# A change to a kernel

A Trainium2 kernel in Tile for eight cores. Each change is traced through the code before it is run; then its result is given, and at the end why.

## The inputs

From the reference program:

~~~python
D_MODEL = 1024
BATCH = 1
SEQ = 512
DEPTH = 1
GRID_W = 64
HEAD_DIM = 64
N_Q_HEADS = 8
N_KV_HEADS = 2
Q_PER_KV = N_Q_HEADS // N_KV_HEADS
ATTN_WIDTH = N_Q_HEADS * HEAD_DIM
KV_WIDTH = N_KV_HEADS * HEAD_DIM
Q_BLOCK = 128
ROPE_THETA = 10000.0
AXIAL_DIM = HEAD_DIM // 2
SSD_D_INNER = D_MODEL
SSD_HEADDIM = 64
SSD_HEADS = SSD_D_INNER // SSD_HEADDIM
SSD_GROUPS = 2
SSD_HEADS_PER_GROUP = SSD_HEADS // SSD_GROUPS
SSD_STATE = 128
CONV_K = 5
CHUNK = 128
CONV_CH = SSD_D_INNER + 2 * SSD_GROUPS * SSD_STATE
N_BRANCH = 2
D_FF = ((8 * D_MODEL // 3 + 255) // 256) * 256
EPS = 1e-6
IN_SPLITS = (ATTN_WIDTH, KV_WIDTH, KV_WIDTH, SSD_D_INNER, CONV_CH, 2 * SSD_HEADS, N_BRANCH * D_MODEL)
D_IN_PROJ = sum(IN_SPLITS)
kernel_name = "hybrid_gqa_ssd_gated_sandwich_block"
_drawn_inputs = setup_float32
def setup_float32(seed: int = 0) -> dict:
    key = jax.random.key(0)
    ks = jax.random.split(key, 24)
    L = DEPTH
    nrm = lambda k, shape, fan_in: jax.random.normal(k, shape, jnp.float32) * fan_in ** -0.5
    gain = lambda k, shape: 1.0 + 0.05 * jax.random.normal(k, shape, jnp.float32)
    dt0 = jnp.exp(jax.random.uniform(ks[6], (2, L, SSD_HEADS), jnp.float32, math.log(1e-3), math.log(1e-1)))
    dt_bias = dt0 + jnp.log(-jnp.expm1(-dt0))
    a_log = jnp.log(jax.random.uniform(ks[7], (2, L, SSD_HEADS), jnp.float32, 1.0, 16.0))
    return {
        "x": jax.random.normal(ks[0], (BATCH, SEQ, D_MODEL), jnp.float32),
        "w_in": nrm(ks[1], (L, D_MODEL, D_IN_PROJ), D_MODEL),
        "q_norm": gain(ks[2], (L, HEAD_DIM)),
        "k_norm": gain(ks[3], (L, HEAD_DIM)),
        "conv_w": nrm(ks[4], (L, CONV_K, CONV_CH), CONV_K),
        "conv_b": 0.02 * jax.random.normal(ks[5], (L, CONV_CH), jnp.float32),
        "dt_bias_f": dt_bias[0],
        "dt_bias_b": dt_bias[1],
        "a_log_f": a_log[0],
        "a_log_b": a_log[1],
        "d_skip": 1.0 + 0.1 * jax.random.normal(ks[8], (L, SSD_HEADS), jnp.float32),
        "ssd_norm": gain(ks[9], (L, SSD_D_INNER)),
        "w_attn_proj": nrm(ks[10], (L, ATTN_WIDTH, D_MODEL), ATTN_WIDTH),
        "w_ssd_proj": nrm(ks[11], (L, SSD_D_INNER, D_MODEL), SSD_D_INNER),
        "w_out": nrm(ks[12], (L, D_MODEL, D_MODEL), D_MODEL),
        "norm1_pre": gain(ks[13], (L, D_MODEL)),
        "norm1_post": gain(ks[14], (L, D_MODEL)),
        "norm2_pre": gain(ks[15], (L, D_MODEL)),
        "norm2_post": gain(ks[16], (L, D_MODEL)),
        "w_gate_up": nrm(ks[17], (L, D_MODEL, 2 * D_FF), D_MODEL),
        "w_down": nrm(ks[18], (L, D_FF, D_MODEL), D_FF),
    }
def setup_float32(seed=0):
    import zlib
    import numpy as np
    out = dict(_drawn_inputs(seed))
    spreads = {}
    factors = {'q_norm': 8.0, 'k_norm': 8.0, 'conv_b': 2.845}
    for name, (base, spread) in spreads.items():
        noise = np.random.default_rng([zlib.crc32(name.encode()), seed]).standard_normal(out[name].shape)
        drawn = base * np.exp(spread * noise) if base else spread * noise
        out[name] = __import__('jax').numpy.asarray(drawn.astype(out[name].dtype))
    for name, factor in factors.items():
        out[name] = (out[name] * factor).astype(out[name].dtype)
    return out
def setup_inputs():
    return {k: jnp.asarray(v).astype(jnp.bfloat16) for k, v in setup_float32(0).items()}
~~~

## The kernel

This version passes the check below. Parts that the changes do not touch are left out, as marked.

~~~python
from contextlib import ExitStack
import numpy as np
import ml_dtypes
import concourse.bass as bass
from concourse import mybir
F32 = mybir.dt.float32
BF = mybir.dt.bfloat16
ALU = mybir.AluOpType
ACT = mybir.ActivationFunctionType
AX = mybir.AxisListType
GROUPS = [list(range(8))]
EPS = 1e-6
def input_shard_spec():
    return {}
def _consts():
    p = np.arange(128)
    mf = (p[:, None] <= p[None, :]).astype(float)
    mb = (p[:, None] >= p[None, :]).astype(float)
    sel = np.zeros((128, 4, 128))
    for h in range(4):
        sel[h * 3:h * 3 + 3, h, :] = 1.0
    inv = 10000.0 ** (-np.arange(0, 32, 2, dtype=np.float32) / 32)
    ang = np.zeros((128, 4, 2, 16), np.float32)
    for b in range(4):
        t = b * 128 + p
        ang[:, b, 0] = (t // 64).astype(np.float32)[:, None] * inv
        ang[:, b, 1] = (t % 64).astype(np.float32)[:, None] * inv
    cb = np.concatenate([np.eye(128), np.ones((128, 128)), mf, mb, 1e30 * (1 - mf), 1e30 * (1 - mb),
                         sel.reshape(128, 512)], axis=1)
    cf = np.concatenate([np.cos(ang).reshape(128, 128), np.sin(ang).reshape(128, 128)], axis=1).astype(np.float32)
    return cb.astype(ml_dtypes.bfloat16), cf
def kernel(tc, ins, outs):
    nc = tc.nc
    pe, dve, act, pool, sp = nc.tensor, nc.vector, nc.scalar, nc.gpsimd, nc.sync
    cb_np, cf_np = _consts()
    cb_d = nc.inline_tensor(cb_np, name="const_bf")
# ... lines 37 to 42 left out
    with (ExitStack() as stack, tc.sbuf_pool(name="sb", bufs=1) as sb, tc.psum_pool(name="ps", bufs=8) as ps,
          tc.manual_schedule(engines={mybir.EngineType.Activation, mybir.EngineType.PE,
                                      mybir.EngineType.DVE, mybir.EngineType.Pool})):
        def T(shape, dt, name, tag=None):
            return sb.tile(shape, dt, name=name, tag=tag or name)
        def P(shape=(128, 512), dt=F32, tag="bank"):
            return ps.tile(list(shape), dt, name=tag, tag=tag, bufs=6 if tag == "bank" else 2)
        def A():
            return P(tag="acc")
        rga = T([128, 8, 64], BF, "rga")
        rgs = T([128, 8, 64], BF, "rgs")
        ry = T([128, 8, 64], BF, "ry")
# ... lines 55 to 58 left out
        rout = [T([128, 8, 256], BF, f"rout{j}") for j in range(2)]
        shared = [rga, rgs, ry, ra] + hall + rpart + rout + rbc
        def tmp(name):
            return sb.tile([128, 512], F32, name=name, tag="tmp", bufs=4)
        zero = T([128, 512], BF, "zero")
        dve.memset(zero[:], 0.0)
        def warm(n):
            b = P()
            for _ in range(n):
                pe.matmul(b[:], lhsT=zero[:, 0:128], rhs=zero[:], start=True, stop=True)
# ... lines 69 to 77 left out
        cf = T([128, 256], F32, "cf")
        pool.dma_start(out=cb[:, 0:256], in_=cb_d[:, 0:256])
        gqk = T([128, 2, 64], BF, "gqk")
        pool.dma_start(out=gqk[:, 0, :], in_=ins["q_norm"][0].partition_broadcast(128))
        pool.dma_start(out=gqk[:, 1, :], in_=ins["k_norm"][0].partition_broadcast(128))
        pool.dma_start(out=cf[:], in_=cf_d[:, :])
        p4 = T([128, 2, 4], BF, "p4")
        for j, nm in ((1, "a_log"), (0, "dt_bias")):
            for k, d in enumerate(["f", "b"]):
                pool.dma_start(out=p4[:, j, 2 * k:2 * k + 2],
                               in_=ins[f"{nm}_{d}"][0, bass.ds(pid * 2, 2)].partition_broadcast(128))
        cw, cbias = ins["conv_w"][0], ins["conv_b"]
# ... lines 90 to 93 left out
        for h in range(2):
            pool.dma_start(out=dsk[h * 64:(h + 1) * 64, :],
                           in_=ins["d_skip"][0, bass.ds(pid * 2 + h, 1)].partition_broadcast(64))
        def wcols(tile, dst, off, n, eng=sp):
            eng.dma_start(out=tile[:, :, dst:dst + n],
                          in_=w_in[:, bass.ds(off, n)].rearrange("(k p) c -> p k c", p=128))
        wt = T([128, 8, 196], BF, "wt")
        wx = T([128, 8, 128], BF, "wx")
        wBC = T([128, 8, 512], BF, "wBC")
        wz = T([128, 8, 128], BF, "wz")
        wga = T([128, 8, 128], BF, "wga")
        wgs = T([128, 8, 128], BF, "wgs")
        sp.dma_start(out=pr[32:37, :], in_=cw[:, bass.ds(pid * 128, 128)])
        sp.dma_start(out=pr[37:38, :], in_=cbias[:, bass.ds(pid * 128, 128)])
# ... lines 108 to 115 left out
        for j, nm in enumerate(["norm1_post", "norm2_pre", "norm2_post", "ssd_norm"]):
            sp.dma_start(out=prn[8 * j:8 * j + 8, :], in_=ins[nm][0].rearrange("(a b) -> a b", b=128))
        wcols(wz, 0, 768 + pid * 128, 128)
        wcols(wga, 0, 3360 + pid * 128, 128)
        wcols(wgs, 0, 4384 + pid * 128, 128)
        wap = T([128, 8, 512], BF, "wap")
        wsp = T([128, 8, 1024], BF, "wsp")
# ... lines 123 to 126 left out
        xo = T([64, 1024], BF, "xo")
        def load_proj():
            for j in range(2):
                act.dma_start(out=wap[64 * j:64 * j + 64], in_=ins["w_attn_proj"][0][:, 512 * j:512 * j + 512]
                              .rearrange("(k p) c -> p k c", p=64))
            act.dma_start(out=xo[:], in_=x[bass.ds(pid * 64, 64), :])
            act.dma_start(out=wsp[:], in_=ins["w_ssd_proj"][0].rearrange("(k p) c -> p k c", p=128))
            act.dma_start(out=wo[:], in_=ins["w_out"][0].rearrange("(k p) c -> p k c", p=128))
        def load_ffn():
            wgu = ins["w_gate_up"][0]
            act.dma_start(out=wg[:], in_=wgu[:, bass.ds(pid * 352, 352)].rearrange("(k p) c -> p k c", p=128))
            act.dma_start(out=wu[:], in_=wgu[:, bass.ds(2816 + pid * 352, 352)].rearrange("(k p) c -> p k c", p=128))
            wdn = ins["w_down"][0]
            act.dma_start(out=wd[:, 0:2, :],
                          in_=wdn[bass.ds(pid * 352, 256), :].rearrange("(k p) c -> p k c", p=128))
            act.dma_start(out=wd[0:96, 2, :], in_=wdn[bass.ds(pid * 352 + 256, 96), :])
            for h in range(2):
                act.dma_start(out=gpost[64 * h:64 * h + 64, :],
                              in_=ins["norm2_post"][0][512 * h:512 * h + 512].partition_broadcast(64))
        gpost = T([128, 512], BF, "gpost")
        ident, ones, triF, triB, bigF, bigB = (cb[:, i * 128:(i + 1) * 128] for i in range(6))
        sel = cb[0:12, 768:1280].rearrange("p (h m) -> p h m", h=4)
        cosv, sinv = (cf[:, 128 * i:128 + 128 * i].rearrange("p (b a i) -> p b a i", b=4, a=2)
                      for i in range(2))
        epst = T([128, 1], F32, "epst")
        dve.memset(epst[:], EPS)
        LNEXP, SILU, EXP = "natural_log_exp_and_others", "silu_and_others", "exp_and_others"
        def rsqrt(dst, src, scale, n):
            v = sb.tile([128, 64], F32, name="rsq", tag="rsq", bufs=4)
            act.activation(v[:, 0:n], src, ACT.Ln, scale=scale, bias=epst[:])
            act.activation(dst, v[:, 0:n], ACT.Exp, scale=-0.5)
        gq = T([128, 2, 64], F32, "gq")
        pool.tensor_scalar(gq[:, 0, :], gqk[:, 0, :], 0.125, None, ALU.mult)
        pool.tensor_copy(gq[:, 1, :], gqk[:, 1, :])
        cosg = T([128, 4, 2, 64], F32, "cosg")
        sing = T([128, 4, 2, 64], F32, "sing")
        for j in range(2):
            cv, sv = (t[:, :, j, :].rearrange("p b (a h i) -> p b a h i", a=2, h=2) for t in (cosg, sing))
            gv = gq[:, j, :].rearrange("p (a h i) -> p a h i", a=2, h=2)
            for h in range(2):
                gb = [gv[:, :, q, :].unsqueeze(1).broadcast_to([128, 4, 2, 16]) for q in range(2)]
                pool.tensor_tensor(cv[:, :, :, h, :], cosv, gb[h], ALU.mult)
                pool.tensor_tensor(sv[:, :, :, h, :], sinv, gb[1 - h], ALU.mult)
        ea = T([128, 4], F32, "ea")
        ssq = T([128, 4, 2], F32, "ssq")
# ... lines 172 to 175 left out
        def squares(t):
            scr = tmp("scr")[:].bitcast(BF)
            act.activation(scr[:, 0:512], xs[t][:, 0:512], ACT.Square, accum_out=ssq[:, t, 0:1])
            dve.scalar_tensor_tensor(scr[:, 512:1024], xs[t][:, 512:1024], 1.0, xs[t][:, 512:1024],
                                     ALU.mult, ALU.mult, accum_out=ssq[:, t, 1:2])
        def scales(p):
            q = slice(2 * p, 2 * p + 2)
            dve.tensor_tensor(sst[:, q], ssq[:, q, 0], ssq[:, q, 1], ALU.add)
            rsqrt(rst[:, q], sst[:, q], 1.0 / 1024, 2)
        def diags(p):
            for t in (2 * p, 2 * p + 1):
                dve.tensor_scalar(drs[:, t, :], ident, rst[:, t:t + 1], None, ALU.mult)
        squares(0)
        squares(1)
# ... lines 190 to 193 left out
        tp2 = P((128, 40), BF)
        pe.transpose(tp2[:, 0:8], pr[0:8, :], ident[0:8, 0:8])
        dve.tensor_copy(g1[:], tp2[:, 0:8])
        xT = T([128, 8, 516], BF, "xT")
# ... lines 198 to 200 left out
        def xbank(p, k):
            return xb[4 * p + k // 2][:, (k % 2) * 256:(k % 2) * 256 + 256]
        def flip_x(p):
            for k in range(8):
                for t in range(2):
                    pe.matmul(xbank(p, k)[:, t * 128:(t + 1) * 128], lhsT=xs[2 * p + t][:, k * 128:(k + 1) * 128],
                              rhs=drs[:, 2 * p + t, :], start=True, stop=True)
        def evac_x(p, ks):
            n = slice(256 * p + 2, 256 * p + 258)
            for k in ks:
                if k % 4 < 2:
                    dve.tensor_scalar(xT[:, k, n], xbank(p, k), g1[:, k:k + 1], None, ALU.mult)
                else:
                    act.activation(xT[:, k, n], xbank(p, k), ACT.Copy, scale=g1[:, k:k + 1])
        flip_x(0)
        for _ in range(4):
# ... lines 217 to 222 left out
        flip_x(1)
        prT = T([128, 32], F32, "prT")
        tpp = tp2[:, 8:40]
        pe.transpose(tpp, pr[32:64, :], ident[32:64, 32:64])
        dve.tensor_scalar(prT[:], tpp, 0.5, None, ALU.mult)
        diagbc = T([128, 20, 128], BF, "diagbc")
        for t in range(5):
            pool.tensor_tensor(diagbc[:, 4 * t:4 * t + 4, :], ident.unsqueeze(1).broadcast_to([128, 4, 128]),
                               prT[:, 6 + 4 * t:10 + 4 * t].unsqueeze(2).broadcast_to([128, 4, 128]), ALU.mult)
        evac_x(1, range(8))
        xh = T([128, 8, 68], BF, "xh")
        dve.tensor_copy(xh[:], xT[:, :, bass.ds(pid * 64, 68)])
        act.activation(ea[:], p4[:, 1, :], ACT.Exp)
        dskf = T([128, 1], F32, "dskf")
        v1 = T([128, 4, 64], BF, "v1")
        dtr = T([128, 4, 4], F32, "dtr")
        stk = T([128, 4, 384], BF, "stk")
        qb = []
        for hb in range(2):
            bk = P()
            v = bk[:, 0:392].rearrange("p (b c) -> p b c", b=2)
            for b in range(2):
                n = (2 * hb + b) * 128 + 2
                for k in range(8):
                    pe.matmul(v[:, b, :], lhsT=xT[:, k, n:n + 128], rhs=wt[:, k, :], start=(k == 0), stop=(k == 7))
            qb.append(v)
        cc = stack.enter_context(tc.collective(replica_groups=GROUPS, shared_outs=[t[:] for t in shared], sems=16))
        A2A = "R P S F -> S P R F"
        H = []
        for hb in range(2):
            v = qb[hb]
            bs = slice(2 * hb, 2 * hb + 2)
            sq = T([128, 2, 2, 64], F32, f"sq{hb}")
            qkv = v[:, :, 0:128].rearrange("p b (j d) -> p b j d", j=2)
            act.activation(sq[:], qkv, ACT.Square)
            t1 = T([128, 2, 2, 64], F32, f"qc{hb}")
            t2 = T([128, 2, 128], F32, f"qs{hb}")
            dve.tensor_tensor(dtr[:, bs, :], v[:, :, 192:196], p4[:, 0:1, :].broadcast_to([128, 2, 4]), ALU.add)
            dve.tensor_tensor(t1[:], qkv, cosg[:, bs], ALU.mult)
            rv, ov, gv = (t.rearrange("p b (a h i) -> p b a h i", a=4, h=2)
                          for t in (v[:, :, 0:128], t2[:], sing[:, bs].rearrange("p b j d -> p b (j d)")))
            for h in range(2):
                dve.tensor_tensor(ov[:, :, :, h, :], rv[:, :, :, 1 - h, :], gv[:, :, :, h, :], ALU.mult)
            ss = T([128, 2, 2], F32, f"ss{hb}")
            dve.tensor_reduce(ss[:], sq[:], AX.X, ALU.add)
            H.append((bs, ss, t1, t2, ov))
        def proj(w, b=None):
            b = b or P()
            for k in range(8):
                pe.matmul(b[:], lhsT=w[:, k, :], rhs=xT[:, k, 2:514], start=(k == 0), stop=(k == 7))
            return b
        bcp = P((128, 272))
        bcv = bcp[:].rearrange("p (c f) -> p c f", c=4)
        for c in range(4):
            for k in range(8):
                pe.matmul(bcv[:, 2 * (c % 2) + c // 2, :], lhsT=wBC[:, k, c * 128:(c + 1) * 128], rhs=xh[:, k, :],
                          start=(k == 0), stop=(k == 7))
        dt = T([128, 4, 4], F32, "dt")
        dta = T([128, 4, 4], F32, "dta")
        lndt = T([128, 4, 4], F32, "lndt")
        adt = T([128, 4, 4], F32, "adt")
        def rstd(hb):
            rs = T([128, 2, 2], F32, f"rs{hb}")
            rsqrt(rs[:].rearrange("p b j -> p (b j)"), H[hb][1][:].rearrange("p b j -> p (b j)"), 1.0 / 64, 4)
            return rs
        def combine(hb):
            bs, ss, t1, t2, ov = H[hb]
            for h in range(2):
                dve.tensor_tensor(ov[:, :, :, h, :], t1[:].rearrange("p b j (a h i) -> p b (j a) h i", a=2, h=2)[:, :, :, h, :],
                                  ov[:, :, :, h, :], ALU.subtract if h == 0 else ALU.add)
        R_ = [rstd(0)]
        act.activation(dta[:], dtr[:], ACT.Abs)
        act.activation(dta[:], dta[:], ACT.Exp, scale=-1.0)
        act.activation(dta[:], dta[:], ACT.Ln, bias=1.0)
        combine(0)
        dve.scalar_tensor_tensor(dt[:], dtr[:], 0.0, dta[:], ALU.max, ALU.add)
        dve.tensor_scalar(lndt[:], dt[:], 1e-37, None, ALU.max)
        R_.append(rstd(1))
        act.activation(lndt[:], lndt[:], ACT.Ln)
        act.preload_act_table_set(EXP)
        ubc = T([128, 4, 68], BF, "ubc")
        dve.tensor_copy(ubc[:], bcv)
        cbc = P((128, 256))
        ccv = cbc[:].rearrange("p (c f) -> p c f", c=4)
        for c in range(4):
            for t in range(5):
                d = 2 * (c % 2) + c // 2
                pe.matmul(ccv[:, d, :], lhsT=diagbc[:, 4 * t + c, :], rhs=ubc[:, d, t:t + 64],
                          start=(t == 0), stop=(t == 4))
        def split3(eng, src, nm):
            a3 = T([128, 4, 4, 3], BF, nm)
            r = [src] + [T([128, 4, 4], F32, f"{nm}r{i}") for i in range(2)]
            for i in range(3):
                eng.tensor_copy(a3[:, :, :, i], r[i][:])
                if i < 2:
                    eng.tensor_tensor(r[i + 1][:], r[i][:], a3[:, :, :, i], ALU.subtract)
            return a3
        pool.tensor_tensor(adt[:], dt[:], ea[:].unsqueeze(1).broadcast_to([128, 4, 4]), ALU.mult)
        d3 = split3(pool, adt, "d3")
        combine(1)
        def qk_hi(hb):
            bs, ss, t1, t2, ov = H[hb]
            qf = T([128, 2, 2, 64], F32, f"qf{hb}")
            dve.tensor_tensor(qf[:], t2[:].rearrange("p b (j d) -> p b j d", j=2),
                              R_[hb][:].unsqueeze(3).broadcast_to([128, 2, 2, 64]), ALU.mult)
            sv = stk[:, bs, :].rearrange("p b (j c d) -> p b j c d", j=3, c=2)
            return sv, qf
        def hi_copies(sv, qf):
            act.activation(sv[:, :, 0:3:2, 0, :], qf[:], ACT.Copy)
            act.activation(sv[:, :, 0, 1, :], qf[:, :, 0, :], ACT.Copy)
        def qk_lo(sv, qf):
            dve.tensor_tensor(sv[:, :, 1, :, :], qf[:, :, 0:1, :].broadcast_to([128, 2, 2, 64]), sv[:, :, 0, :, :],
                              ALU.subtract)
            dve.tensor_tensor(sv[:, :, 2, 1, :], qf[:, :, 1, :], sv[:, :, 2, 0, :], ALU.subtract)
        Q = [qk_hi(0)]
        tbc = T([128, 4, 64], F32, "tbc")
        thbc = T([128, 4, 64], F32, "thbc")
        dve.tensor_tensor(tbc[:].rearrange("p (g j) f -> p g j f", g=2), ccv.rearrange("p (g j) f -> p g j f", g=2),
                          prT[:, 26:30].rearrange("p (j g) -> p g j", g=2).unsqueeze(3).broadcast_to([128, 2, 2, 64]),
                          ALU.add)
        act.activation(thbc[:], tbc[:], ACT.Tanh)
        Q.append(qk_hi(1))
        sbc = T([128, 8, 2, 64], BF, "sbc")
        sb4 = sbc[:].rearrange("p (g q) j f -> p g q (j f)", g=2)
        th_, t_ = (t[:].rearrange("p (g j) f -> p g (j f)", g=2) for t in (thbc, tbc))
        dve.scalar_tensor_tensor(sb4[:, :, 0, :], th_, 1.0, t_, ALU.add, ALU.mult)
        dve.tensor_copy(sb4[:, :, 1:4, :], sb4[:, :, 0:1, :].broadcast_to([128, 2, 3, 128]))
        inc = sum(cc.remote_dma_broadcast_einops(rbc[j][:], sbc[:, :, j, :], remote_sem=cc.sems[15], rearrange=A2A)
                  for j in range(2))
        cc.wait_inc(cc.sems[15], inc, acquire=[t[:] for t in rbc])
        for q in Q:
            hi_copies(*q)
        apos = T([128, 4, 4], F32, "apos")
        adts = T([128, 4, 4], F32, "adts")
        R = T([12, 512], BF, "R")
        abig = [T([128, 4, 128], F32, f"abig{c}", ["wx", "cosg", "sing", None][c]) for c in range(4)]
        def cumsums():
            cs = P()
            csv = cs[:, 0:48].rearrange("p (b h c) -> p b h c", b=4, h=4)
            for d, tri in ((0, triF), (1, triB)):
                h = slice(2 * d, 2 * d + 2)
                pe.matmul(csv[:, :, h, :], lhsT=tri, rhs=d3[:, :, h, :], start=True, stop=False)
                for j in range(1, 4) if d else range(3):
                    o_, n = (slice(0, j), j) if d else (slice(j + 1, 4), 3 - j)
                    pe.matmul(csv[:, o_, h, :], lhsT=ones, rhs=d3[:, j:j + 1, h, :].broadcast_to([128, n, 2, 3]),
                              start=False, stop=(j == 2 + d))
            dve.tensor_reduce(apos[:], csv, AX.X, ALU.add)
            pool.tensor_tensor(adts[:], apos[:], lndt[:], ALU.add)
            a3 = split3(pool, apos, "a3")
            return a3
        ux = T([128, 516], BF, "ux")
        pool.memset(ux[:, 0:2], 0.0)
        pool.memset(ux[:, 514:516], 0.0)
        bx = proj(wx)
        a3 = cumsums()
        for q in Q:
            qk_lo(*q)
        act.activation(ux[:, 2:514], bx[:], ACT.Copy)
        load_proj()
        diag = T([128, 5, 128], BF, "diag")
        for j in range(5):
            dve.tensor_scalar(diag[:, j, :], ident, prT[:, j:j + 1], None, ALU.mult)
        for c in (2, 0, 3, 1):
            pool.tensor_tensor(abig[c][:], (bigB if c >= 2 else bigF).unsqueeze(1).broadcast_to([128, 4, 128]),
                               adts[:, :, c].unsqueeze(2).broadcast_to([128, 4, 128]), ALU.subtract)
        pool.tensor_copy(dskf[:], dsk[:])
        ddsk = T([128, 128], BF, "ddsk")
        pool.tensor_scalar(ddsk[:], ident, dskf[:], None, ALU.mult)
        id32 = T([128, 128], F32, "id32")
        pool.tensor_copy(id32[:], ident)
        fold = T([128, 128], F32, "fold")
        pool.tensor_copy(fold[:], ident)
        for h in range(2):
            q = slice(64 * h, 64 * h + 64)
            pool.tensor_copy(fold[q, 64 - 64 * h:128 - 64 * h], ident[q, q])
        qs = [P((128, 512), BF) for _ in range(3)]
        for b in range(4):
            n = slice(b * 128, b * 128 + 128)
            pe.transpose(qs[0][:, n], stk[:, b, 0:128], ident)
            pe.transpose(qs[1][:, n], stk[:, b, 256:384], ident)
            pe.transpose(qs[2][:, n], stk[:, b, 128:256], ident)
        QQ = T([128, 512], BF, "QQ")
        KK = T([128, 512], BF, "KK")
        QL = T([128, 512], BF, "QL")
        act.activation(KK[:], qs[1][:], ACT.Copy)
        dve.tensor_copy(QQ[:], qs[0][:])
        dve.tensor_copy(QL[:], qs[2][:])
        for hb in range(2):
            act.activation(v1[:, 2 * hb:2 * hb + 2, :], qb[hb][:, :, 128:192], ACT.Copy)
        def rows(a3):
            rT = P((12, 512), BF)
            for b in range(4):
                pe.transpose(rT[:, b * 128:(b + 1) * 128], a3[:, b, :, :].rearrange("p h s -> p (h s)"), ident)
            dve.tensor_copy(R[:], rT[:])
        pbs = [None] * 4
        ptT = [None] * 4
        def score(b):
            n = slice(b * 128, b * 128 + 128)
            s = P()
            pe.matmul(s[:], lhsT=QQ[:, n], rhs=KK[:], start=True, stop=False)
            pe.matmul(s[:], lhsT=QL[:, n], rhs=KK[:], start=False, stop=True)
            negm = T([128, 1], F32, f"negm{b}")
            dve.tensor_reduce(negm[:], s[:], AX.X, ALU.max, negate=True)
            pb = T([128, 512], BF, f"pb{b}")
            psum = T([128, 1], F32, f"psum{b}")
            act.activation(pb[:], s[:], ACT.Exp, bias=negm[:], accum_out=psum[:])
            pbs[b] = pb, psum
        def soft(b):
            pb, psum = pbs[b]
            dve.reciprocal(psum[:], psum[:])
            dve.tensor_scalar(pb[:], pb[:], psum[:], None, ALU.mult)
        def flip(b):
            pt_ = P((128, 512), BF)
            for c in range(4):
                pe.transpose(pt_[:, c * 128:(c + 1) * 128], pbs[b][0][:, c * 128:(c + 1) * 128], ident)
            pT = T([128, 512], BF, f"pT{b}")
            dve.tensor_copy(pT[:], pt_[:])
            ptT[b] = pT
        def pv(b):
            for c in range(4):
                pe.matmul(o[0:64, b * 128:b * 128 + 128], lhsT=v1[:, c, :], rhs=ptT[b][:, c * 128:(c + 1) * 128],
                          start=(c == 0), stop=(c == 3))
        if True:
            score(0)
            score(1)
            score(2)
            score(3)
            xc = A()
            for tap in range(5):
                pe.matmul(xc[:], lhsT=diag[:, tap, :], rhs=ux[:, tap:tap + 512], start=(tap == 0), stop=(tap == 4))
            tx, thx = tmp("tx"), tmp("thx")
            act.activation(tx[:], xc[:], ACT.Identity, bias=prT[:, 5:6])
            act.activation(thx[:], tx[:], ACT.Tanh)
            rows(a3)
            soft(0)
            soft(1)
            CBs = []
            for b in range(4):
                s = P()
                pe.matmul(s[:], lhsT=rbc[0][:, 2 * b:2 * b + 2, :].rearrange("p r f -> p (r f)"),
                          rhs=rbc[1][:].rearrange("p r f -> p (r f)"), start=True, stop=True)
                t = T([128, 512], BF, f"CB{b}")
                if b % 2 == 1:
                    act.activation(t[:], s[:], ACT.Copy)
                else:
                    dve.tensor_copy(t[:], s[:])
                CBs.append(t)
            def decay(h):
                banks = []
                for d in (1, 0):
                    c = 2 * d + h
                    al = P()
                    pe.matmul(al[:], lhsT=sel[:, c, :], rhs=R[:], start=True, stop=True)
                    df = tmp("df")
                    dve.tensor_tensor(df[:], al[:], abig[c][:].rearrange("p b l -> p (b l)"), ALU.add)
                    banks.append((al, df))
                return banks
            banks0 = decay(0)
            xcT = T([128, 512], BF, "xcT")
            dve.scalar_tensor_tensor(xcT[:], thx[:], 1.0, tx[:], ALU.add, ALU.mult)
            soft(2)
            soft(3)
            flip(0)
            xp = P((128, 512), BF, "acc")
            for b in range(4):
                pe.transpose(xp[:, b * 128:(b + 1) * 128], xcT[:, b * 128:(b + 1) * 128], ident)
            xd = T([128, 512], BF, "xd")
            dve.tensor_copy(xd[:], xp[:])
            flip(1)
            zb = proj(wz)
            sz = T([128, 512], BF, "sz")
            y = A()
            pe.matmul(y[:], lhsT=ddsk[:], rhs=xcT[:], start=True, stop=False)
            def decays(h, banks, E):
                (bb, db), (bf, df) = banks
                ef = T([128, 512], BF, f"ef{h}", f"pb{h}")
                dg = E[:].rearrange("p (b f) -> p b f", b=4)[:, :, 0:128]
                def diagonal():
                    act.activation(dg, db[:].rearrange("p (b l) -> p b l", b=4), ACT.Exp, scale=-1.0)
                    act.activation(ef[:], df[:], ACT.Exp, scale=-1.0)
                    dve.tensor_tensor(dg, dg, ef[:].rearrange("p (b l) -> p b l", b=4), ALU.add)
                if h:
                    diagonal()
                for b in range(4):
                    n = 128 * b
                    e = E[:, 512 * b:512 * b + 512]
                    if b > 0:
                        act.activation(e[:, 0:n], bb[:, 0:n], ACT.Exp, scale=-1.0, bias=adts[:, b, 2 + h:3 + h])
                    if b < 3:
                        act.activation(e[:, n + 128:512], bf[:, n + 128:512], ACT.Exp, scale=-1.0,
                                       bias=adts[:, b, h:h + 1])
                    if b == 1 and not h:
                        diagonal()
            def mix(h, E):
                for b in range(4):
                    m = sb.tile([128, 512], BF, name="m", tag="m", bufs=4)
                    dve.tensor_tensor(m[:], E[:, 512 * b:512 * b + 512], CBs[b][:], ALU.mult)
                    pe.matmul(y[64 * h:64 * h + 64, :], lhsT=xd[:, b * 128 + h * 64:b * 128 + h * 64 + 64], rhs=m[:],
                              start=False, stop=(b == 3))
            def gate_act(i, b, dst):
                th = T([128, 512], BF, f"th{i}")
                act.activation(th[:], b[:], ACT.Tanh, scale=0.5)
                g = T([128, 8, 64], BF, f"g{i}")
                dve.tensor_scalar(g[:].rearrange("p s f -> p (s f)"), th[:], 0.5, 0.5, ALU.mult, ALU.add)
                inc = cc.remote_dma_broadcast_einops(dst[:], g[:], remote_sem=cc.sems[i], rearrange=A2A)
                cc.wait_inc(cc.sems[i], inc, acquire=[dst[:]])
            E0, E1 = (T([128, 2560], BF, f"E{h}", ("diagbc", "wBC")[h]) for h in range(2))
            decays(0, banks0, E0)
            thz = tmp("thz")
            act.activation(thz[:], zb[:], ACT.Tanh, scale=0.5)
            flip(2)
            banks1 = decay(1)
            o = A()
            pv(0)
            pv(1)
            mix(0, E0)
            flip(3)
            decays(1, banks1, E1)
            dve.scalar_tensor_tensor(sz[:], thz[:], 1.0, zb[:], ALU.add, ALU.mult)
            pv(2)
            pv(3)
            ao = T([64, 8, 64], BF, "ao")
            act.activation(ao[:].rearrange("p s f -> p (s f)"), o[0:64, :], ACT.Copy)
            inc = sum(cc.remote_dma_broadcast_einops(ra[64 * j:64 * j + 64], ao[:], remote_sem=cc.sems[2],
                                                     rearrange=A2A) for j in range(2))
            cc.wait_inc(cc.sems[2], inc, acquire=[ra[:]])
            def wide(t):
                return t[:].rearrange("p s f -> p (s f)")
            xoT = T([128, 8, 64], BF, "xoT", "pT1")
            tpx = P((128, 512), BF)
            for k in range(8):
                pe.transpose(tpx[:, k * 64:(k + 1) * 64], xo[:, k * 128:(k + 1) * 128], ident[0:64, 0:64])
            gT = T([128, 32], F32, "gT")
            gTb = T([128, 32], BF, "gTb")
            tpg = P((128, 32), BF)
            pe.transpose(tpg[:], prn[:], ident[0:32, 0:32])
            dve.tensor_copy(wide(xoT), tpx[:])
            dve.tensor_copy(gT[:], tpg[:])
            dve.tensor_copy(gTb[:], tpg[:])
            ga_ = proj(wga)
            gate_act(0, ga_, rga)
            mix(1, E1)
            aps = [None, None]
            def attn_proj():
                aps[:] = [P(), P()]
                for c in range(4):
                    for k in range(8):
                        for h in range(2):
                            p_ = slice(64 * h, 64 * h + 64)
                            pe.matmul(aps[h][:, c * 64:(c + 1) * 64], lhsT=wap[p_, k, c * 128:c * 128 + 128],
                                      rhs=ra[p_, k, :], start=(k == 0), stop=(k == 7))
            yz = T([128, 8, 64], BF, "yz", "pb3")
            dve.scalar_tensor_tensor(yz[:].rearrange("p s f -> p (s f)"), y[:], 0.5, sz[:], ALU.mult, ALU.mult)
            inc = cc.remote_dma_broadcast_einops(ry[:], yz[:], remote_sem=cc.sems[3], rearrange=A2A)
            cc.wait_inc(cc.sems[3], inc, acquire=[ry[:]])
            gs_ = proj(wgs)
            gate_act(1, gs_, rgs)
            attn_proj()
            def rsums(b, src, k):
                pe.matmul(b[:, 0:64], lhsT=ones, rhs=src[:, k, :], start=(k == 0), stop=(k == 7))
            def rstd_of(b, nm):
                rb = T([128, 64], BF, f"rstdb{nm}")
                rsqrt(rb[:], b[:, 0:64], 1.0 / 1024, 64)
                return rb[:].unsqueeze(1)
            def gain(c, h, src=None):
                c = c - 8 + 4 * h
                return (src or gT)[:, c:c + 4].unsqueeze(2).broadcast_to([128, 4, 64])
            def bank4(b):
                return b[:, 0:256].rearrange("p (s f) -> p s f", s=4)
            def bank3(b):
                return b[:].rearrange("p (s f) -> p s f", s=8)
            def half_(t, h):
                return t[:, 4 * h:4 * h + 4, :]
            def project(w, rhs, h, b=None, cs=range(4)):
                b = b or P()
                for c in cs:
                    for k in range(8):
                        pe.matmul(b[:, c * 64:(c + 1) * 64], lhsT=w[:, k, (4 * h + c) * 128:(4 * h + c) * 128 + 128],
                                  rhs=rhs[:, k, :], start=(k == 0), stop=(k == 7))
                return b
# ... lines 603 to 613 left out
            def ssd_out(q):
                b = P((128, 128))
                for c in range(2):
                    for k in range(8):
                        n = (2 * q + c) * 128
                        pe.matmul(b[:, c * 64:(c + 1) * 64], lhsT=wsp[:, k, n:n + 128], rhs=ryg[:, k, :],
                                  start=(k == 0), stop=(k == 7))
                return b
            def mixed(q, b):
                cs = slice(2 * q, 2 * q + 2)
                dve.tensor_tensor(m2[:, cs, :], b[:].rearrange("p (s f) -> p s f", s=2), gsr[:, cs, :], ALU.mult)
                dve.tensor_tensor(mx[:, cs, :], m1[:, cs, :], m2[:, cs, :], ALU.add)
            def out_proj(q):
                for c in range(8):
                    for k in (2 * q, 2 * q + 1):
                        pe.matmul(wos[c // 4][:, (c % 4) * 64:(c % 4) * 64 + 64], lhsT=wo[:, k, c * 128:(c + 1) * 128],
                                  rhs=mx[:, k, :], start=False, stop=(k == 7 and c % 4 == 3))
# ... lines 631 to 636 left out
            for h in range(2):
                dve.tensor_tensor(half_(m1, h), bank4(aps[h]), half_(rga, h), ALU.mult)
            b = P()
            for k in range(8):
# ... lines 641 to 653 left out
            s1 = T([128, 8, 64], BF, "s1", "qs1")
            wg1 = tmp("wg1")[:].rearrange("p (s f) -> p s f", s=8)
            b = A()
            for h in range(2):
# ... lines 658 to 667 left out
            for h in range(2):
                dve.tensor_tensor(half_(wg1, h), half_(wg1, h), rr, ALU.mult)
                dve.tensor_tensor(half_(x1, h), half_(wg1, h), half_(xoT, h), ALU.add)
                act.activation(half_(s2, h), half_(x1, h), ACT.Square)
                for k in range(4 * h, 4 * h + 4):
# ... lines 673 to 692 left out
            def gate_up(k, m):
                n = 128 if m < 2 else 96
                for q, w in ((0, wg), (3, wu)):
                    pe.matmul(gu[q + m][0:n, :], lhsT=w[:, k, m * 128:m * 128 + n], rhs=hall[k // 2][:, :, k % 2, :],
                              start=(k == 0), stop=(k == 7))
# ... lines 698 to 711 left out
            def down(bk, c, m):
                n = 128 if m < 2 else 96
                pe.matmul(bk[:], lhsT=wd[0:n, m, c * 128:(c + 1) * 128], rhs=fa[0:n, m, :],
                          start=(m == 0), stop=(m == 2))
# ... lines 716 to 772 left out
~~~

## The check

Each version is built for the chip and then run in the instruction-level simulator with its race detector on. The run must end, and the outputs must be finite and agree with the reference within bounds. A version can fail by a data race, a semaphore race, a deadlock, NaN or inf, wrong values, a read of memory that it has not written, or a refusal by the build. The simulator fills memory that was never written with NaN and refuses most reads of bytes that still belong to an earlier tile. Tile gives a tile its slot at its first write; tiles of one tag take their slots in the order in which the code first writes them, while other ready work may be reordered; a deadlock over slots is found when the kernel is built. The race detector takes semaphore waits and drains, with what follows from them, as order. Queue order serves between TensorE's matmuls and transposes, except in the row-tile case below; on another engine it does not order a compute instruction's write after an earlier compute instruction's read, whatever the distance. It also counts as data races, when nothing orders them, two engines on one PSUM bank and 32-partition quadrant, reads included; two matmuls from different row tiles of one tiling mode into one bank and quadrant; and two Pool instructions in which different Q7 cores both read or both write the same 16 partitions, the cores being counted from each operand's start partition. A wait on an engine's compute instruction covers its earlier compute instructions. Most reads of SBUF or PSUM bytes last written under another tensor's name are refused, padding included.

## Change 1, to the kernel above

~~~diff
--- before.py
+++ after.py
@@ -148,6 +148,8 @@
         sel = cb[0:12, 768:1280].rearrange("p (h m) -> p h m", h=4)
         cosv, sinv = (cf[:, 128 * i:128 + 128 * i].rearrange("p (b a i) -> p b a i", b=4, a=2)
                       for i in range(2))
+        mhalf = T([128, 4], F32, "mhalf")
+        dve.memset(mhalf[:], -0.5)
         epst = T([128, 1], F32, "epst")
         dve.memset(epst[:], EPS)
         LNEXP, SILU, EXP = "natural_log_exp_and_others", "silu_and_others", "exp_and_others"
@@ -156,8 +158,8 @@
             act.activation(v[:, 0:n], src, ACT.Ln, scale=scale, bias=epst[:])
             act.activation(dst, v[:, 0:n], ACT.Exp, scale=-0.5)
         gq = T([128, 2, 64], F32, "gq")
-        pool.tensor_scalar(gq[:, 0, :], gqk[:, 0, :], 0.125, None, ALU.mult)
-        pool.tensor_copy(gq[:, 1, :], gqk[:, 1, :])
+        pool.tensor_copy(gq[:, 0, :], gqk[:, 0, :])
+        pool.tensor_scalar(gq[:, 1, :], gqk[:, 1, :], 8.0, None, ALU.mult)
         cosg = T([128, 4, 2, 64], F32, "cosg")
         sing = T([128, 4, 2, 64], F32, "sing")
         for j in range(2):
@@ -226,13 +228,17 @@
         pe.transpose(tpp, pr[32:64, :], ident[32:64, 32:64])
         dve.tensor_scalar(prT[:], tpp, 0.5, None, ALU.mult)
         diagbc = T([128, 20, 128], BF, "diagbc")
-        for t in range(5):
+        for t in range(3):
             pool.tensor_tensor(diagbc[:, 4 * t:4 * t + 4, :], ident.unsqueeze(1).broadcast_to([128, 4, 128]),
                                prT[:, 6 + 4 * t:10 + 4 * t].unsqueeze(2).broadcast_to([128, 4, 128]), ALU.mult)
+        def act_diags(a, b):
+            for i in range(a, b):
+                act.activation(diagbc[:, i, :], ident, ACT.Copy, scale=prT[:, 6 + i:7 + i])
         evac_x(1, range(8))
         xh = T([128, 8, 68], BF, "xh")
         dve.tensor_copy(xh[:], xT[:, :, bass.ds(pid * 64, 68)])
         act.activation(ea[:], p4[:, 1, :], ACT.Exp)
+        act_diags(12, 15)
         dskf = T([128, 1], F32, "dskf")
         v1 = T([128, 4, 64], BF, "v1")
         dtr = T([128, 4, 4], F32, "dtr")
@@ -249,12 +255,16 @@
         cc = stack.enter_context(tc.collective(replica_groups=GROUPS, shared_outs=[t[:] for t in shared], sems=16))
         A2A = "R P S F -> S P R F"
         H = []
+        def sumsq(hb):
+            dve.tensor_reduce(H[hb][1][:], H[hb][5][:], AX.X, ALU.add)
         for hb in range(2):
             v = qb[hb]
             bs = slice(2 * hb, 2 * hb + 2)
             sq = T([128, 2, 2, 64], F32, f"sq{hb}")
             qkv = v[:, :, 0:128].rearrange("p b (j d) -> p b j d", j=2)
             act.activation(sq[:], qkv, ACT.Square)
+            if hb == 0:
+                act_diags(15, 20)
             t1 = T([128, 2, 2, 64], F32, f"qc{hb}")
             t2 = T([128, 2, 128], F32, f"qs{hb}")
             dve.tensor_tensor(dtr[:, bs, :], v[:, :, 192:196], p4[:, 0:1, :].broadcast_to([128, 2, 4]), ALU.add)
@@ -263,9 +273,9 @@
                           for t in (v[:, :, 0:128], t2[:], sing[:, bs].rearrange("p b j d -> p b (j d)")))
             for h in range(2):
                 dve.tensor_tensor(ov[:, :, :, h, :], rv[:, :, :, 1 - h, :], gv[:, :, :, h, :], ALU.mult)
-            ss = T([128, 2, 2], F32, f"ss{hb}")
-            dve.tensor_reduce(ss[:], sq[:], AX.X, ALU.add)
-            H.append((bs, ss, t1, t2, ov))
+            H.append((bs, T([128, 2, 2], F32, f"ss{hb}"), t1, t2, ov, sq))
+            if hb == 0:
+                sumsq(0)
         def proj(w, b=None):
             b = b or P()
             for k in range(8):
@@ -283,25 +293,29 @@
         adt = T([128, 4, 4], F32, "adt")
         def rstd(hb):
             rs = T([128, 2, 2], F32, f"rs{hb}")
-            rsqrt(rs[:].rearrange("p b j -> p (b j)"), H[hb][1][:].rearrange("p b j -> p (b j)"), 1.0 / 64, 4)
+            v = T([128, 2, 2], F32, f"rv{hb}")
+            pool.tensor_scalar(v[:], H[hb][1][:], 64 * EPS, None, ALU.add)
+            pool.tensor_tensor(rs[:], v[:], mhalf[:].rearrange("p (b j) -> p b j", b=2), ALU.pow)
             return rs
         def combine(hb):
-            bs, ss, t1, t2, ov = H[hb]
+            bs, ss, t1, t2, ov, sq = H[hb]
             for h in range(2):
                 dve.tensor_tensor(ov[:, :, :, h, :], t1[:].rearrange("p b j (a h i) -> p b (j a) h i", a=2, h=2)[:, :, :, h, :],
                                   ov[:, :, :, h, :], ALU.subtract if h == 0 else ALU.add)
-        R_ = [rstd(0)]
         act.activation(dta[:], dtr[:], ACT.Abs)
         act.activation(dta[:], dta[:], ACT.Exp, scale=-1.0)
         act.activation(dta[:], dta[:], ACT.Ln, bias=1.0)
-        combine(0)
         dve.scalar_tensor_tensor(dt[:], dtr[:], 0.0, dta[:], ALU.max, ALU.add)
         dve.tensor_scalar(lndt[:], dt[:], 1e-37, None, ALU.max)
-        R_.append(rstd(1))
+        ubc = T([128, 4, 68], BF, "ubc")
+        act.activation(ubc[:], bcv, ACT.Copy)
         act.activation(lndt[:], lndt[:], ACT.Ln)
         act.preload_act_table_set(EXP)
-        ubc = T([128, 4, 68], BF, "ubc")
-        dve.tensor_copy(ubc[:], bcv)
+        for hb in range(2):
+            act.activation(v1[:, 2 * hb:2 * hb + 2, :], qb[hb][:, :, 128:192], ACT.Copy)
+        R_ = [rstd(0)]
+        sumsq(1)
+        combine(0)
         cbc = P((128, 256))
         ccv = cbc[:].rearrange("p (c f) -> p c f", c=4)
         for c in range(4):
@@ -319,9 +333,9 @@
             return a3
         pool.tensor_tensor(adt[:], dt[:], ea[:].unsqueeze(1).broadcast_to([128, 4, 4]), ALU.mult)
         d3 = split3(pool, adt, "d3")
-        combine(1)
+        R_.append(rstd(1))
         def qk_hi(hb):
-            bs, ss, t1, t2, ov = H[hb]
+            bs, ss, t1, t2, ov, sq = H[hb]
             qf = T([128, 2, 2, 64], F32, f"qf{hb}")
             dve.tensor_tensor(qf[:], t2[:].rearrange("p b (j d) -> p b j d", j=2),
                               R_[hb][:].unsqueeze(3).broadcast_to([128, 2, 2, 64]), ALU.mult)
@@ -334,14 +348,14 @@
             dve.tensor_tensor(sv[:, :, 1, :, :], qf[:, :, 0:1, :].broadcast_to([128, 2, 2, 64]), sv[:, :, 0, :, :],
                               ALU.subtract)
             dve.tensor_tensor(sv[:, :, 2, 1, :], qf[:, :, 1, :], sv[:, :, 2, 0, :], ALU.subtract)
-        Q = [qk_hi(0)]
         tbc = T([128, 4, 64], F32, "tbc")
         thbc = T([128, 4, 64], F32, "thbc")
         dve.tensor_tensor(tbc[:].rearrange("p (g j) f -> p g j f", g=2), ccv.rearrange("p (g j) f -> p g j f", g=2),
                           prT[:, 26:30].rearrange("p (j g) -> p g j", g=2).unsqueeze(3).broadcast_to([128, 2, 2, 64]),
                           ALU.add)
         act.activation(thbc[:], tbc[:], ACT.Tanh)
-        Q.append(qk_hi(1))
+        combine(1)
+        Q = [qk_hi(0)]
         sbc = T([128, 8, 2, 64], BF, "sbc")
         sb4 = sbc[:].rearrange("p (g q) j f -> p g q (j f)", g=2)
         th_, t_ = (t[:].rearrange("p (g j) f -> p g (j f)", g=2) for t in (thbc, tbc))
@@ -350,6 +364,10 @@
         inc = sum(cc.remote_dma_broadcast_einops(rbc[j][:], sbc[:, :, j, :], remote_sem=cc.sems[15], rearrange=A2A)
                   for j in range(2))
         cc.wait_inc(cc.sems[15], inc, acquire=[t[:] for t in rbc])
+        Q.append(qk_hi(1))
+        diag = T([128, 5, 128], BF, "diag")
+        for j in range(5):
+            dve.tensor_scalar(diag[:, j, :], ident, prT[:, j:j + 1], None, ALU.mult)
         for q in Q:
             hi_copies(*q)
         apos = T([128, 4, 4], F32, "apos")
@@ -375,13 +393,14 @@
         pool.memset(ux[:, 514:516], 0.0)
         bx = proj(wx)
         a3 = cumsums()
+        act.activation(ux[:, 2:514], bx[:], ACT.Copy)
         for q in Q:
             qk_lo(*q)
-        act.activation(ux[:, 2:514], bx[:], ACT.Copy)
-        load_proj()
-        diag = T([128, 5, 128], BF, "diag")
-        for j in range(5):
-            dve.tensor_scalar(diag[:, j, :], ident, prT[:, j:j + 1], None, ALU.mult)
+        xc = A()
+        for tap in range(5):
+            pe.matmul(xc[:], lhsT=diag[:, tap, :], rhs=ux[:, tap:tap + 512], start=(tap == 0), stop=(tap == 4))
+        tx, thx = tmp("tx"), tmp("thx")
+        act.activation(tx[:], xc[:], ACT.Identity, bias=prT[:, 5:6])
         for c in (2, 0, 3, 1):
             pool.tensor_tensor(abig[c][:], (bigB if c >= 2 else bigF).unsqueeze(1).broadcast_to([128, 4, 128]),
                                adts[:, :, c].unsqueeze(2).broadcast_to([128, 4, 128]), ALU.subtract)
@@ -407,8 +426,8 @@
         act.activation(KK[:], qs[1][:], ACT.Copy)
         dve.tensor_copy(QQ[:], qs[0][:])
         dve.tensor_copy(QL[:], qs[2][:])
-        for hb in range(2):
-            act.activation(v1[:, 2 * hb:2 * hb + 2, :], qb[hb][:, :, 128:192], ACT.Copy)
+        act.activation(thx[:], tx[:], ACT.Tanh)
+        load_proj()
         def rows(a3):
             rT = P((12, 512), BF)
             for b in range(4):
@@ -443,19 +462,7 @@
                 pe.matmul(o[0:64, b * 128:b * 128 + 128], lhsT=v1[:, c, :], rhs=ptT[b][:, c * 128:(c + 1) * 128],
                           start=(c == 0), stop=(c == 3))
         if True:
-            score(0)
-            score(1)
-            score(2)
-            score(3)
-            xc = A()
-            for tap in range(5):
-                pe.matmul(xc[:], lhsT=diag[:, tap, :], rhs=ux[:, tap:tap + 512], start=(tap == 0), stop=(tap == 4))
-            tx, thx = tmp("tx"), tmp("thx")
-            act.activation(tx[:], xc[:], ACT.Identity, bias=prT[:, 5:6])
-            act.activation(thx[:], tx[:], ACT.Tanh)
             rows(a3)
-            soft(0)
-            soft(1)
             CBs = []
             for b in range(4):
                 s = P()
@@ -467,6 +474,10 @@
                 else:
                     dve.tensor_copy(t[:], s[:])
                 CBs.append(t)
+            score(0)
+            score(1)
+            score(2)
+            score(3)
             def decay(h):
                 banks = []
                 for d in (1, 0):
@@ -478,18 +489,20 @@
                     banks.append((al, df))
                 return banks
             banks0 = decay(0)
+            soft(0)
             xcT = T([128, 512], BF, "xcT")
             dve.scalar_tensor_tensor(xcT[:], thx[:], 1.0, tx[:], ALU.add, ALU.mult)
-            soft(2)
-            soft(3)
-            flip(0)
-            xp = P((128, 512), BF, "acc")
+            soft(1)
+            banks1 = decay(1)
+            zb = proj(wz, A())
+            xp = P((128, 512), BF)
             for b in range(4):
                 pe.transpose(xp[:, b * 128:(b + 1) * 128], xcT[:, b * 128:(b + 1) * 128], ident)
             xd = T([128, 512], BF, "xd")
             dve.tensor_copy(xd[:], xp[:])
-            flip(1)
-            zb = proj(wz)
+            flip(0)
+            soft(2)
+            soft(3)
             sz = T([128, 512], BF, "sz")
             y = A()
             pe.matmul(y[:], lhsT=ddsk[:], rhs=xcT[:], start=True, stop=False)
@@ -530,17 +543,16 @@
             decays(0, banks0, E0)
             thz = tmp("thz")
             act.activation(thz[:], zb[:], ACT.Tanh, scale=0.5)
+            decays(1, banks1, E1)
+            ga_ = proj(wga)
+            mix(0, E0)
+            dve.scalar_tensor_tensor(sz[:], thz[:], 1.0, zb[:], ALU.add, ALU.mult)
+            flip(1)
             flip(2)
-            banks1 = decay(1)
+            flip(3)
             o = A()
-            pv(0)
-            pv(1)
-            mix(0, E0)
-            flip(3)
-            decays(1, banks1, E1)
-            dve.scalar_tensor_tensor(sz[:], thz[:], 1.0, zb[:], ALU.add, ALU.mult)
-            pv(2)
-            pv(3)
+            for b in range(4):
+                pv(b)
             ao = T([64, 8, 64], BF, "ao")
             act.activation(ao[:].rearrange("p s f -> p (s f)"), o[0:64, :], ACT.Copy)
             inc = sum(cc.remote_dma_broadcast_einops(ra[64 * j:64 * j + 64], ao[:], remote_sem=cc.sems[2],
@@ -556,12 +568,12 @@
             gTb = T([128, 32], BF, "gTb")
             tpg = P((128, 32), BF)
             pe.transpose(tpg[:], prn[:], ident[0:32, 0:32])
+            gate_act(0, ga_, rga)
+            mix(1, E1)
+            gs_ = proj(wgs)
             dve.tensor_copy(wide(xoT), tpx[:])
             dve.tensor_copy(gT[:], tpg[:])
             dve.tensor_copy(gTb[:], tpg[:])
-            ga_ = proj(wga)
-            gate_act(0, ga_, rga)
-            mix(1, E1)
             aps = [None, None]
             def attn_proj():
                 aps[:] = [P(), P()]
@@ -575,7 +587,6 @@
             dve.scalar_tensor_tensor(yz[:].rearrange("p s f -> p (s f)"), y[:], 0.5, sz[:], ALU.mult, ALU.mult)
             inc = cc.remote_dma_broadcast_einops(ry[:], yz[:], remote_sem=cc.sems[3], rearrange=A2A)
             cc.wait_inc(cc.sems[3], inc, acquire=[ry[:]])
-            gs_ = proj(wgs)
             gate_act(1, gs_, rgs)
             attn_proj()
             def rsums(b, src, k):
~~~

### Trace

1. Hunks, in order.
- New tile `mhalf` [128,4] F32, DVE memset to -0.5.
- `gq`: q gain is no longer scaled by 0.125; k gain is scaled by 8.
- `diagbc`: Pool builds t = 0..2 (indices 0..11); ACT builds 12..19 in `act_diags`.
- `sumsq`: the reduction becomes a function; H tuples gain `sq`.
- `rstd`: Ln/Exp on ACT becomes add and `ALU.pow` on Pool, with new tiles `rv0`, `rv1`.
- `ubc` copy moves from DVE to ACT; the `v1` copies move up; combine, qk_hi and tbc are reordered.
- `diag`, the `ux` copy, the `xc` conv and `tx` move before the abig work; `thx` and `load_proj` move after KK.
- `rows` and the CB matmuls precede the scores; `decay(1)` moves up; `zb` goes to tag "acc", `xp` to tag "bank".
- `decays(1)` moves before `mix(0)`; flips 1..3 and all pv move after `mix(0)`; `ga_` and `gs_` projections move up.

2. Is the gain algebra kept? Old: (ss/64 + EPS)^-0.5, q gain × 0.125. New: `64 * EPS` added to ss, power -0.5, which is (1/8)·(ss/64 + EPS)^-0.5. For q the 1/8 replaces 0.125; for k the 8.0 cancels it. The values agree. `mhalf` has 4 columns, viewed as [128,2,2], matching `v` and `rs`; DVE writes all of it before Pool reads. Every Pool operand of the `gq` and `rstd` code is in SBUF starting at partition 0. The Trainium skill does not say whether Pool takes a power in a tensor_tensor, so that legality stays unproven.

3. Does `act_diags` cover the rest? Old index 4t+c used column 6+4t+c of prT. New index i uses 6+i: i=12 reads 18, i=19 reads 25. Pool covers 0..11, ACT 12..14 and then 15..19. All 20 are written before the cbc matmuls in code. `evac_x` uses the same form, Copy with a [128,1] scale. It closes.

4. Is `ss` or `sq` read too early? `sumsq(0)` follows H.append for hb=0; its `sq` was written by the Square. `rstd(0)` follows it. `sumsq(1)` comes before `R_.append(rstd(1))`. Both unpacking sites, `combine` and `qk_hi`, now take six names. Closed by those lines.

5. PSUM bcp and qb: ACT now reads `bcv`, and `v1` is copied from qb[0] and qb[1] earlier, where DVE also read. Tile orders accesses of two engines to one bank of a tensor. `v1` has its tile before these writes, and its reader is pv. No hole here.

6. Can conv deadlock? PE runs bx, cumsums, xc. ACT runs hi_copies, `ux`, then `tx`. xc needs `ux` (ACT, ready after bx) and `diag` (DVE, written before qk_lo). `tx` needs xc. KK needs transposes that follow xc on PE, and `qk_lo` does not wait on `tx`. The order is consistent.

7. Tag "tmp", 4 slots: tx, thx, df0 (d=1), df0 (d=0) fill it. The df tiles of `decay(1)` need the slots of tx and thx, whose last reader is `xcT`; `xcT` is on DVE ahead of `decay(1)`. `thz` needs a df of h=0, last read in `decays(0)`, ahead of it on ACT. No cycle.

8. Tag "acc", 2 slots: xc, zb, y, o. y takes xc's slot, free after `tx`. o takes zb's, free after `sz`, which precedes pv in code. Consistent by itself.

9. Tag "bank", 6 slots: after the scores drain through their Exps, the four `al` banks, xp and flip(0)'s pt_ fill six. `ga_` needs one; xp is released by the `xd` copy on DVE, which comes before the decays. It gets one.

10. Now the single-slot SBUF tags. `decays` has `ef = T([128, 512], BF, f"ef{h}", f"pb{h}")`; `score` has `pb = T([128, 512], BF, f"pb{b}")`, whose tag is its name. The pool has bufs=1, so ef0 shares one slot with pb0 and ef1 with pb1. A slot is given up only after every accessor of the earlier tile. Who reads pb0 and pb1 last? `flip(b)`: `pe.transpose(pt_..., pbs[b][0]..., ident)`.
- h=0: `flip(0)` stands before `decays(0, banks0, E0)`, so PE has issued it without needing ef0. Good.
- h=1: the new order is `decays(0)`, thz, `decays(1, banks1, E1)`, `ga_`, `mix(0, E0)`, `sz`, `flip(1)`. In the old code `flip(1)` preceded even `decays(0)`. So ef1's first write now precedes the last read of pb1 in code.

11. Is that only a delay? Run the queues, which `tc.manual_schedule(engines={Activation, PE, DVE, Pool})` keeps in the written order.
- ACT: in `decays(1)`, `if h: diagonal()` comes first. It writes dg, then `act.activation(ef[:], df[:], ACT.Exp, scale=-1.0)`. This needs the slot of tag pb1, so it waits for PE's transposes in `flip(1)`.
- PE: after `flip(0)`, the y matmul and `ga_`, it meets `mix(0)`: four matmuls with `rhs=m[:]`, then `flip(1)`. So `flip(1)` is behind the matmuls of mix(0).
- DVE: after the add of `decays(0)` comes the add of `decays(1)`: `dve.tensor_tensor(dg, dg, ef[:]...)`, and only then the `m` multiplies of `mix(0)`. The first m is behind an add that needs ef1.

12. The cycle: ef1's Exp (ACT) waits for flip(1) (PE); flip(1) stands behind mix(0)'s first matmul, b=0; that matmul waits for m (DVE); m stands behind the add of `decays(1)`; the add waits for ef1's Exp. Could `m` escape through its 4 slots? No: its slots are free, but DVE does not reach the multiply. Could ef1 take another slot? The tag has one. Could DVE or PE run ahead? All the engines concerned are listed in manual_schedule, and their queues are in order apart from weight loads on PE. Nothing breaks the cycle.

13. Remaining places, briefly. ef1 is the only such reversal found: yz uses pb3 and xoT uses pT1, both first written after flip(3) and pv in code. E0 on "diagbc" and E1 on "wBC" follow the last matmuls that read those. abig on "wx", "cosg" and "sing" follows their readers. `gs_` takes a bank after several are free.

14. Weighing: the pow on Pool is an open question of legality, with no line against it. The slot cycle between ef1 and pb1 is certain in the written order and arises while slots are assigned. The forecast is a deadlock, expected to be reported when the kernel is built.

Verdict before the run: it deadlocks (chance of passing: 4 in 100).

### Result

The version deadlocked.

~~~text
concourse.bass_interp.DeadlockException: Deadlock detected!
Tile ef1_718 (needed by I-720, InstActivation from kernel.py::515) is waiting for a slot of tag 'pb1' of pool 'sb' (bufs=1); all of that tag's slots are held by pb1_633.
If the tiles on a line above must be live at the same time, raise bufs= for their tag or give some of them another tag.
Core 0, ins I-721, InstTensorTensor from kernel.py::516 deadlocked waiting for instruction I-720, InstActivation from kernel.py::515 to complete in instruction I-721
Core 0, ins I-722, InstActivation from kernel.py::525 deadlocked waiting for instruction I-720, InstActivation from kernel.py::515 to start in instruction I-722
Core 0, ins I-723, InstActivation from kernel.py::523 deadlocked waiting for instruction I-722, InstActivation from kernel.py::525 to start in instruction I-723
Core 0, ins I-724, InstActivation from kernel.py::525 deadlocked waiting for instruction I-722, InstActivation from kernel.py::525 to start in instruction I-724
Core 0, ins I-724, InstActivation from kernel.py::525 deadlocked waiting for instruction I-723, InstActivation from kernel.py::523 to start in instruction I-724
Core 0, ins I-725, InstActivation from kernel.py::523 deadlocked waiting for instruction I-724, InstActivation from kernel.py::525 to start in instruction I-725
Core 0, ins I-725, InstActivation from kernel.py::523 deadlocked waiting for instruction I-723, InstActivation from kernel.py::523 to start in instruction I-725
Core 0, ins I-726, InstActivation from kernel.py::525 deadlocked waiting for instruction I-722, InstActivation from kernel.py::525 to start in instruction I-726
Core 0, ins I-726, InstActivation from kernel.py::525 deadlocked waiting for instruction I-725, 
~~~

## Trying a fix

Steps 10 to 12 found this fault. The message confirms them: `ef1_718`, needed by the activation I-720, waits for tag 'pb1' (bufs=1), held by `pb1_633`, and I-721 waits behind it. A repair must put `flip(1)` before `decays(1, banks1, E1)` and ahead of `mix(0, E0)` on TensorE.

~~~diff
--- before.py
+++ after.py
@@ -502,4 +502,5 @@
             dve.tensor_copy(xd[:], xp[:])
             flip(0)
+            flip(1)
             soft(2)
             soft(3)
@@ -548,5 +549,4 @@
             mix(0, E0)
             dve.scalar_tensor_tensor(sz[:], thz[:], 1.0, zb[:], ALU.add, ALU.mult)
-            flip(1)
             flip(2)
             flip(3)
~~~

`soft(1)` precedes `flip(0)`, so `flip(1)` can run there and free pb1 before ef1. With four `al` banks and pt_ of `flip(0)`, its bank is the sixth, taken from xp after the `xd` copy; `ga_` then takes a bank freed by the pT0 copy, earlier on VectorE than the decay adds. The deadlock may have hidden a value fault, chiefly in the Pool `ALU.pow`, or a fault in left-out lines. No second cycle shows in the printed queues, so passing is likelier than not. Chance of passing: 77 in 100.

The patched version passed the check.

The run shows the ring gone and nothing else failing the check; it tests no other hunk alone, and the patched version was not run on a chip. The patch cures the fault. It gives up `flip(1)` behind `mix(0, E0)`: its copy now precedes `soft(2)`. "A repair must put `flip(1)` before" is too strong: a tag other than 'pb1' for `ef1` would also cut the ring.

## Why change 1 failed

A tile that borrows another's only slot waits for every access of that tile, so no such access may stand, through the queues, behind the new tile's first write; here the last one is the read in `flip(1)`. `decays` borrows by its tag `f"pb{h}"`, in a pool with `bufs=1`. In the passing kernel `flip(1)` came before both calls of `decays`, which protected these lines. The message prints the slot and the waiting add; the TensorE part follows from the code.

On a chip. The build stops while the instructions are being ordered, so no program exists and nothing reaches a chip.

The trace in hindsight. Steps 10 to 12 decided it, and they hold. Step 9's count of six banks is right for the version traced. Step 1 overstates some moves: `flip(3)`, `pv(2)` and `pv(3)` already stood after `mix(0)`, and `diag` and the `ux` copy already stood before the abig work; nothing later rests on this. The patched version keeps the Pool `ALU.pow`, so the check accepts it; its use on a chip was not run.

To carry over. When a change reorders calls in a manually scheduled kernel, list each tile that takes over the slot of an earlier tile of its tag, and check that no access of the old tile stands, through the engine queues, behind the new tile's first write. A tag with one slot leaves no other slot to take.
